# A change to a kernel

A Trainium2 kernel in Tile. Each change is traced through the code before it is run; then its result is given, and at the end why.

## The inputs

From the reference program:

~~~python
D_MODEL = 1024
BATCH = 1
SEQ = 1024
DEPTH = 1
GRID_W = 64
CTX_LEN = 256
NA_HEADS = 8
NA_DH = 64
NA_W = NA_HEADS * NA_DH
NA_KH = 8
NA_KW = 16
GDN_HEADS = 4
GDN_DK = 128
GDN_DV = 128
GDN_W = GDN_HEADS * GDN_DV
GDN_QKV_W = 2 * GDN_HEADS * GDN_DK + GDN_W
GDN_CHUNK = 64
CONV_K = 5
ROPE_AXIS_DIM = GDN_DK // 2
ROPE_BASE = 10000.0
EPS = 1e-6
MIX_W = NA_W + GDN_W
IN_WIDTHS = (NA_W, NA_W, NA_W, NA_W, GDN_QKV_W, GDN_W, 2 * GDN_HEADS, 2 * GDN_HEADS)
IN_DIM = sum(IN_WIDTHS)
IN_SPLITS = tuple(int(s) for s in np.cumsum(IN_WIDTHS)[:-1])
kernel_name = 'hybrid_natten_gdn_diffusion_block'
_drawn_inputs = setup_inputs
def setup_inputs(seed: int = 0) -> dict:
    key = jax.random.key(seed)
    ks = jax.random.split(key, 16)
    f32 = jnp.float32
    nrm = lambda kk, shape, s: jax.random.normal(kk, shape, f32) * s
    x = nrm(ks[0], (BATCH, SEQ, D_MODEL), 1.0)
    c = nrm(ks[1], (BATCH, D_MODEL), 1.0)
    ctx = nrm(ks[2], (BATCH, CTX_LEN, D_MODEL), 1.0)
    c_ctx = nrm(ks[3], (D_MODEL,), 1.0)
    w_ada = nrm(ks[4], (DEPTH, D_MODEL, 3 * D_MODEL), 0.5 * D_MODEL ** -0.5)
    b_ada = nrm(ks[5], (DEPTH, 3 * D_MODEL), 0.01)
    g_pre = 1.0 + nrm(ks[6], (DEPTH, D_MODEL), 0.02)
    g_post = 1.0 + nrm(ks[7], (DEPTH, D_MODEL), 0.02)
    w_in = nrm(ks[8], (DEPTH, D_MODEL, IN_DIM), D_MODEL ** -0.5)
    conv_w = nrm(ks[9], (DEPTH, CONV_K, GDN_QKV_W), CONV_K ** -0.5)
    rpb = nrm(ks[10], (DEPTH, NA_HEADS, 2 * NA_KH - 1, 2 * NA_KW - 1), 0.1)
    A_log = jnp.log(jax.random.uniform(ks[11], (DEPTH, 2, GDN_HEADS), f32, 1.0, 16.0))
    dt = jnp.exp(jax.random.uniform(ks[12], (DEPTH, 2, GDN_HEADS), f32,
                                    math.log(1e-3), math.log(1e-1)))
    dt_bias = dt + jnp.log(-jnp.expm1(-dt))
    gdn_norm_w = 1.0 + nrm(ks[13], (DEPTH, GDN_DV), 0.02)
    w_out = nrm(ks[14], (DEPTH, MIX_W, D_MODEL), MIX_W ** -0.5)
    return {'x': x, 'c': c, 'ctx': ctx, 'c_ctx': c_ctx, 'w_ada': w_ada, 'b_ada': b_ada,
            'g_pre': g_pre, 'g_post': g_post, 'w_in': w_in, 'conv_w': conv_w, 'rpb': rpb,
            'A_log': A_log, 'dt_bias': dt_bias, 'gdn_norm_w': gdn_norm_w, 'w_out': w_out}
def setup_inputs(seed=0):
    import zlib
    import numpy as np
    out = dict(_drawn_inputs(seed))
    spreads = {}
    factors = {'b_ada': 4.821, 'g_pre': 6.551, 'g_post': 8.0, 'rpb': 8.0, 'gdn_norm_w': 8.0}
    for name, (base, spread) in spreads.items():
        noise = np.random.default_rng([zlib.crc32(name.encode()), seed]).standard_normal(out[name].shape)
        drawn = base * np.exp(spread * noise) if base else spread * noise
        out[name] = jnp.asarray(drawn.astype(out[name].dtype))
    for name, factor in factors.items():
        out[name] = (out[name] * factor).astype(out[name].dtype)
    return out
~~~

## The kernel

This version passes the check below. Parts that the changes do not touch are left out, as marked.

~~~python
import math
from contextlib import ExitStack
import ml_dtypes
import numpy as np
import concourse.bass as bass
import concourse.tile as tile
from concourse import mybir
from concourse._compat import with_exitstack
F32 = mybir.dt.float32
F32R = mybir.dt.float32r
I32 = mybir.dt.int32
AF = mybir.ActivationFunctionType
# ... lines 13 to 16 left out
P = 128
D = 1024
# ... lines 19 to 135 left out
class K:
# ... lines 137 to 159 left out
    def setup(self, ctx):
        tc, nc, I = self.tc, self.nc, self.I
        self.cp = ctx.enter_context(tc.tile_pool(name="cp", bufs=1, side="left"))
        self.dp = ctx.enter_context(tc.tile_pool(name="dp", bufs=1, space=DRAM))
# ... lines 164 to 178 left out
    def phase0(self):
# ... lines 180 to 185 left out
        np_, vp, ps = self.np, self.vp, self.ps
# ... lines 187 to 189 left out
        with tc.tile_pool(name="p0", bufs=1, side="right", reuse_waits="tile") as p0:
            nc = self.nc = InOrder(self)
            g0, g1 = [2, 3, 4, 5], [6, 7, 8, 9]
            at = lambda nm, tag, b: ps.tile([P, 512], F32, name=nm, tag=tag, bufs=b)
# ... lines 194 to 300 left out
            def run(g, n):
                for _ in range(n):
                    next(g, None)
# ... lines 304 to 324 left out
            rbt = lambda nm: p0.tile([P, 512], F32, name=f"rb{nm}", tag="rb", bufs=2)
# ... lines 326 to 382 left out
            def load_rows(src, nm, ss, tag, bufs):
                for i in range(src.shape[0] // P):
                    x = p0.tile([P, D], F32, name=f"xr{nm}{i}", tag=tag, bufs=bufs)
                    chain(x, src[i * P:i * P + P, :])
                    nc.scalar.activation(x, x, AF.Square, accum_out=ss[:, i:i + 1])
            def load_t(src, nm, tag, bufs, kk):
                r = []
                for k in range(0, KC, kk):
                    w = p0.tile([P, kk, D // kk], F32, name=f"xt{nm}{k}", tag=tag, bufs=bufs)
# ... lines 392 to 414 left out
            for g in gates:
                next(g)
# ... lines 417 to 446 left out
        self.load(
            bass.AP(gd.tensor, gd.offset, [[SKEW + 1, 16], [16 * SKEW + 31, 8], [1, RPB_LEN]]),
            bass.AP(f.tensor, 0, [[0, 16], [0, 8], [1, RPB_LEN]]))
        self.gate = None
    def res_gate(self, cv, ps, q):
        nc, I = self.nc, self.I
        n = 256 * q
        st = lambda nm: self.wp.tile([P, 512], F32, name=nm, tag="st", bufs=4)
# ... lines 455 to 461 left out
        for k, w in enumerate(wts):
# ... lines 463 to 475 left out
    def load_w(self, pool, c0, n, tag, bufs=(3, 4, 4), halves=2, load=None, ks=None, dst=None, later=None):
# ... lines 477 to 497 left out
    def mm_chan(self, ps, w, hh, hl, t0, n, perm=False, ks=range(KC), first=True):
# ... lines 499 to 511 left out
    def mm_tok(self, ps, w, c0, n, xsel, ks=range(KC)):
# ... lines 513 to 545 left out
    def mm_qk(self, ps, w, i, gr, ks=range(KC), half=None):
# ... lines 547 to 559 left out
                         ks=ks)
    def qk_out(self, p, i, gr, src):
        nc = self.nc
        n, scale, c0 = 512 if gr < 2 else CT, 1.0 if i else 0.125, S * i + 512 * gr
        src, rows = src[:, :n], slice(P * p, P * p + P)
        hi, lo = (self.wp.tile([P, 512], F32R, name=f"s{c}_{'qk'[i]}{p}{gr}", tag="st", bufs=4)[:, :n] for c in "hl")
        kv = lambda v, o: v.rearrange(f"p (n {o}) -> p n c r", r=4, c=64) if i and gr < 2 else v
        nc.scalar.activation(kv(hi, "c r"), kv(src, "r c"), AF.Copy, scale=scale)
        if i:
            nc.vector.tensor_tensor(kv(lo, "c r"), kv(src, "r c"), kv(hi, "c r").bitcast(F32), ALU.subtract)
        else:
            nc.vector.scalar_tensor_tensor(lo, src, scale, hi.bitcast(F32), ALU.mult, ALU.subtract)
        nc.sync.dma_start(self.qk_dram[0, rows, c0:c0 + n], hi.bitcast(F32))
        nc.sync.dma_start(self.qk_dram[1, rows, c0:c0 + n], lo.bitcast(F32))
    def na_proj(self, ap, ps, pairs):
        for p in pairs:
            for i in range(2):
                w = self.load_w(self.wp, 512 * i + P * p, P, f"n{'qk'[i]}{p}")
                for gr in (2, 0, 1)[1 - i:]:
                    pq = ps.tile([P, 512], F32, name=f"p{'qk'[i]}{p}_{gr}", tag="pj", bufs=3)
                    self.mm_qk(pq, w, i, gr)
                    self.qk_out(p, i, gr, pq)
                    yield
            yield from self.gate_proj(ap, ps, p, 1536 + P * p)
    def gate_proj(self, ap, ps, j, c0, w=None):
        nc = self.nc
        w = w or self.load_w(self.wp, c0, P, f"gz{j}")
        for gr in range(2):
            pz = ps.tile([P, 512], F32, name=f"pz{j}_{gr}", tag="pj", bufs=3)
            self.mm_chan(pz, w, self.hh, self.hl, 512 * gr, 512)
            z = self.wp.tile([P, 512], F32, name=f"st_z{j}{gr}", tag="st", bufs=4)
            nc.scalar.activation(z, pz, AF.Tanh, scale=0.5)
            nc.vector.scalar_tensor_tensor(z, z, 1.0, pz, ALU.add, ALU.mult)
            nc.sync.dma_start(self.z_dram[P * j:P * j + P, 512 * gr:512 * gr + 512], z)
            yield
    def na_load(self, na, p):
        nc = self.nc
        if p % 2 == 0:
            na = self.pf
        qk = []
        for hh in range(2):
            r0 = P * p + 64 * hh
            kk = na.tile([P, S + CT], F32, name=f"kk{p}_{hh}", tag=f"kk{hh}")
            for i in range(2):
                self.load(kk[64 * i:64 * i + 64], self.qk_dram[i, r0:r0 + 64, S:])
            qs = []
            for i, c in enumerate("hl"):
                q = na.tile([P, S], F32, name=f"q{c}{p}_{hh}", tag=f"q{c}{hh}")
                for j in range(2):
                    self.load(q[64 * j:64 * j + 64], self.qk_dram[i, r0:r0 + 64, :S])
                qs.append(q)
            qk.append((tuple(q.bitcast(F32R) for q in qs), kk.bitcast(F32R)))
        gd = self.g_dram[:, :]
        gts = []
        for hh in range(2):
            gt = na.tile([P, GW], F32, name=f"gt{p}_{hh}", tag=f"gt{hh}")
            base = RPB_FRONT + (2 * p + hh) * 465 + 3 * 31 + 7
            self.load(gt, bass.AP(gd.tensor, gd.offset + base, [[SKEW, P], [1, GW]]))
            gts.append(gt)
        vv = na.tile([P, 2 * S], F32, name=f"vv{p}", tag="vv").rearrange("p (t n d) -> p t n d", t=4, n=4)
        vd = self.v_dram.rearrange("n c r d -> (c r) n d")
        for ct in range(4):
            c0, n = 4 * KCOL0[ct], 4 * NCOLS[ct]
            self.load(vv[:n, ct], vd[c0:c0 + n, :, P * p:P * p + P])
        return qk, gts, vv
    def pe(self, r):
        if self.last_pe:
            self.order(r, self.last_pe)
        self.last_pe = r.ins.name
    def na_attn(self, na, ps):
        nc = self.nc
        def load(p):
            qk, gts, vv = self.na_pairs.pop(p) if p in self.na_pairs else self.na_load(na, p)
            self.na_first = self.na_first or self.last_load
            self.na_last = self.last_load
            return qk, gts, vv
# ... lines 636 to 641 stand in the diff
        pairs, zs = {0: load(0)}, {}
        for rt in range(2):
            load_z(0, rt)
        units = [(p, rt, ct) for p in range(4) for rt in range(2) for ct in range(4)]
        sums, po, rb, turned, scores = {}, {}, {}, {}, {}
        row = lambda p, rt: zs[p, rt].rearrange("p (a t c) -> p a t c", a=8, t=4)
        def values(j):
            p, rt, ct = units[j]
            if ct == 0:
                po[p, rt] = ps.tile([P, 4, P], F32, name=f"po{p}_{rt}", tag="po", bufs=1)
            self.na_values(p, rt, ct, pairs[p][2], [turned.pop((j, hh)) for hh in range(2)], po[p, rt])
            if ct < 3:
                return
            nc.vector.tensor_tensor(row(p, rt), po[p, rt].rearrange("p t (a c) -> p a t c", a=8), row(p, rt), ALU.mult)
            rs = self.nw.tile([P, 8], F32, name=f"rs{p}_{rt}", tag="rs", bufs=2)
            nc.vector.reciprocal(rs, sums[p, rt].rearrange("p a b -> p (a b)"))
            rb[j] = self.nw.tile([P, 640], F32, name=f"rb{p}_{rt}", tag="pt", bufs=3)[:, :512].rearrange(
                "p (a b) -> p a b", a=8)
            nc.gpsimd.tensor_scalar(rb[j], bc(rs.unsqueeze(2), [P, 8, 64]), 0.5, None, ALU.mult)
        def end(j):
            p, rt, _ = units[j]
            pt = ps.tile([P, 512], F32, name=f"prt{p}_{rt}", tag="po", bufs=1)
            for ct in range(4):
                self.pe(nc.tensor.transpose(pt[:, ct * P:(ct + 1) * P],
                                            rb[j][:, 2 * ct:2 * ct + 2, :].rearrange("p a b -> p (a b)"), self.ident))
            nc.vector.tensor_tensor(row(p, rt), pt.rearrange("p (t a c) -> p a t c", t=4, a=8), row(p, rt), ALU.mult)
            if p < 3:
                self.load(self.m_dram[P * p:P * p + P, 512 * rt:512 * rt + 512], zs[p, rt])
                load_z(p + 1, rt)
            else:
                self.split_m(3, zs[p, rt], 512 * rt)
            if rt == 0:
                return
            if p == 2:
                self.clock += 4
                w = [self.pf.tile([P, n], F32, name=f"early_{t}", tag=t)[:, :D]
                     for t, n in (("qh0", S), ("ql0", S), ("qh1", S), ("ql1", S), ("kk0", S + CT), ("kk1", S + CT))]
                self.split_w(W_ORDER[0], *w[:2])
                self.split_w(W_ORDER[1], *w[2:4])
                self.ms[0] = tuple(v.bitcast(F32R) for v in w[4:])
                self.split_later(self.m_dram[0:P, :], *w[4:])
                self.clock -= 4
        for i in range(2 * len(units) + 3):
            if i < 2 * len(units):
                j, hh = divmod(i, 2)
                p, rt, ct = units[j]
                if (ct, hh) == (0, 0):
                    sums[p, rt] = self.nw.tile([P, 4, 2], F32, name=f"sums{p}_{rt}", tag="sums", bufs=2)
                scores[i] = self.na_scores(ps, p, rt, ct, hh, pairs[p], sums[p, rt])
                if p < 3 and (rt, ct, hh) == (0, 2, 0):
                    self.gate = self.scan_loads
                    pairs[p + 1] = load(p + 1)
                    self.gate = None
            if i >= 3 and i % 2:
                values((i - 3) // 2)
            yield
            if 1 <= i <= 2 * len(units):
                turned[divmod(i - 1, 2)] = self.na_turn(ps, *scores.pop(i - 1))
            if i >= 4 and i % 8 == 2:
                end((i - 4) // 2)
            self.split_piece(1, 2)
            yield
    def split_w(self, k, hi, lo):
        self.wo[k] = (hi.bitcast(F32R), lo.bitcast(F32R))
        self.split_later(self.I["w_out"][k * P:(k + 1) * P, :], hi, lo)
    def split_later(self, src, hi, lo):
        self.pieces.extend((src[:, o:o + 512], hi[:, o:o + 512], lo[:, o:o + 512]) for o in (0, 512))
        self.load_pieces()
    def load_pieces(self):
        while self.pieces and len(self.staged) < 2:
            src, hi, lo = self.pieces.pop(0)
            self.nraw += 1
            raw = self.g3.tile([P, 512], F32, name=f"raw{self.nraw}", tag="wor", bufs=2)
            self.load(raw, src, self.na_last)
            self.staged.append((self.clock, raw, hi, lo))
    def split_piece(self, n=1, wait=0):
        nc = self.nc
        self.clock += 1
        for _ in range(n):
            if not self.staged or self.clock - self.staged[0][0] < wait:
                return
            _, raw, hi, lo = self.staged.pop(0)
            self.order(nc.scalar.copy(hi.bitcast(F32R), raw), self.last_exp)
            nc.gpsimd.tensor_tensor(lo.bitcast(F32R), raw, hi, ALU.subtract)
            self.load_pieces()
    def split_m(self, k, z, o=0):
        nc = self.nc
        if k not in self.ms:
            if k == 3:
                w = self.g3.tile([P, 18, P], F32, name=f"m{k}", tag="kq", bufs=2).rearrange("p t c -> p (t c)")
                w = w[:, :D], w[:, D:2 * D]
            else:
                w = [self.g3.tile([P, 10, P], F32, name=f"m{c}{k}", tag="kt", bufs=2).rearrange("p t c -> p (t c)")[:, :D]
                     for c in "hl"]
            self.ms[k] = tuple(v.bitcast(F32R) for v in w)
        hi, lo = (v[:, o:o + z.shape[1]] for v in self.ms[k])
        nc.scalar.copy(hi, z)
        nc.vector.tensor_tensor(lo, z, hi.bitcast(F32), ALU.subtract)
    def na_scores(self, ps, p, rt, ct, hh, pair, sums):
        nc = self.nc
        u = 4 * rt + ct
        nco = NCOLS[ct]
        n, m = 12 * nco, 4 * nco
        mo = MOFF[(rt, CTYPE[ct])]
        gt = pair[1][hh]
        gv = bass.AP(gt.tensor, gt[:, (4 * (1 - rt)) * 31 + GCOL0[ct]:].offset,
                     [list(gt.ap[0]), [4 * 31, 3], [1, nco], [31, 4]])
        if ct != 2:
            self.gm[hh] = self.gms[self.gmi % 3]
            self.gmi += 1
            r = nc.gpsimd.tensor_tensor(self.gm[hh][:, 384 - n:384].rearrange("p (n c r) -> p n c r", c=nco, r=4), gv,
                                    self.mk[:, mo:mo + n].rearrange("p (n c r) -> p n c r", c=nco, r=4), ALU.add)
            self.last_gm = r.ins.name
        gm = self.gm[hh]
        sc = ps.tile([P, 1024], F32, name=f"sc{p}_{u}_{hh}", tag="sc", bufs=1)
        pl, pc = sc[:, :512], sc[:, 512:768]
        qs, kk = pair[0][hh]
        for i, a in enumerate(qs):
            self.pe(nc.tensor.matmul(pc, a[:, u * P:(u + 1) * P], kk[:, S:S + CT], start=(i == 0), stop=(i == 1)))
        kv = kk[:, 256 * rt:256 * rt + 768].rearrange("p (n f) -> p n f", f=256)[:, :, 4 * KCOL0[ct]:4 * KCOL0[ct] + m]
        for i, a in enumerate(qs):
            self.pe(nc.tensor.matmul(pl[:, 512 - n:].rearrange("p (n f) -> p n f", f=m), a[:, u * P:(u + 1) * P], kv,
                                     start=(i == 0), stop=(i == 1)))
        nm = self.nw.tile([P, 1], F32, name=f"nm{p}_{u}_{hh}", tag="nm", bufs=4)
        pt = self.nw.tile([P, 640], F32, name=f"pt{p}_{u}_{hh}", tag="pt", bufs=3)
        nc.vector.tensor_tensor_reduce(pt[:, 384 - n:], sc[:, 512 - n:768], gm[:, 384 - n:], -1.0, 3.0e38, ALU.add, ALU.min, nm)
# ... lines 768 to 785 stand in the diff
        nc = self.nc
        m = 4 * NCOLS[ct]
        for cc in range(2):
            for hh in (1, 0):
                hb = 64 * hh
                self.pe(nc.tensor.matmul(po[hb:hb + 64, ct, :], self.vcx[:, cc, P * p + hb:P * p + hb + 64],
                                         turned[hh][1][:, cc, :], start=(cc == 0), stop=False, tile_position=(0, hb)))
        for rc in range(3):
            for hh in (1, 0):
                hb = 64 * hh
                self.pe(nc.tensor.matmul(po[hb:hb + 64, ct, :], vv[:m, ct, rt + rc, hb:hb + 64],
                                         turned[hh][0][:m, rc * P:(rc + 1) * P],
                                         start=False, stop=(rc == 2), tile_position=(0, hb)))
    def phase2(self):
        tc, nc, I = self.tc, self.nc, self.I
        ps = self.ps
        with tc.tile_pool(name="cv", bufs=1, side="right", reuse_waits="tile") as cv:
            self.yd = {}
            rope = cv.tile([P, 1536], F32, name="rope")
            nc.sync.dma_start(rope, I["rope"])
            self.ssq = self.cp.tile([P, 4, 8], F32, name="ssq")
            self.fill, self.ready = self.projections(cv), []
            kq, conv, toks = {}, {}, {}
            def step(h, c):
                if c in "QKV":
                    i = "QKV".index(c)
                    conv[c] = self.conv(cv, ps, 4 * i + h, f"{'qkv'[i]}{h}", i > 0)
                elif c == "p":
                    next(self.fill)
                elif c == "G":
                    self.gate_prep(cv, ps)
                elif c == "F":
                    self.delta_front(cv, ps, h, kq[h])
                elif c == "R":
                    self.res_gate(cv, ps, h)
                elif c == "T":
                    toks[h] = self.qk_tok(cv, ps, h, conv["Q"], conv["K"], rope)
                elif c == "B":
                    kq[h] = self.qk_back(cv, ps, h, toks[h])
                else:
                    for t0 in (0, 2, 6):
                        n = 2 if t0 == 0 else 4
                        pt = ps.tile([P, 4, P], F32, name=f"vtp{h}_{t0}", tag="tb", bufs=2)
                        for t in range(t0, t0 + n):
                            nc.tensor.transpose(pt[:, t - t0, :], conv["V"][:, self.col(t):self.col(t) + P], self.ident)
                        vs = self.wp.tile([P, 512], F32, name=f"vs{h}_{t0}", tag="st", bufs=4).rearrange("p (t c) -> p t c", t=4)
                        nc.scalar.activation(vs[:, :n, :], pt[:, :n, :], AF.Copy, scale=0.5)
                        nc.sync.dma_start(self.vt_dram[h][:, t0:t0 + n, :], vs[:, :n, :])
            blocks = iter(())
            for h in range(4):
                for c in "QK":
                    step(h, c)
                    next(blocks, None)
                for _ in blocks:
                    pass
                step(h - 1, "F") if h else step(h, "G")
                if h == 3:
                    blocks = self.inv_pairs(cv)
                for c in ("RVpppTUpB", "RppVTpUBp", "RVTpUpB", "VRppTppUB")[h]:
                    step(h, c)
                    next(blocks, None)
            step(3, "F")
            for _ in blocks:
                pass
    def projections(self, pool):
        for h in range(1, 4):
            yield from self.gate_proj(pool, self.ps, 4 + h, 3584 + P * h)
        yield from self.na_proj(pool, self.ps, [1])
        w = self.load_w(self.wp, [(1024, 264)], 264, "nv0", halves=4)
        for t in range(2, 12, 2):
            self.values(pool, w, 0, [t % 10, t % 10 + 1], 2 if t == 2 else 1)
            yield
        self.ready.append(True)
        yield from self.na_proj(pool, self.ps, [2, 3])
    def conv(self, cv, ps, chunk, tag, has_ctx):
        nc = self.nc
# ... lines 862 to 888 left out
    def qk_tok(self, cv, ps, h, qa, ka, rope):
        nc, col = self.nc, self.col
        toks = []
        for which, acc in ((1, qa), (0, ka)):
# ... lines 893 to 909 left out
            for t0, n, pt, tok in pts:
# ... lines 911 to 913 left out
                if t0:
                    rot = cv.tile([P, 4, P], F32, name=f"rot{h}_{which}{t0}", tag="sr", bufs=2)
                    x5, r5 = (v.rearrange("p t (a s c) -> p (t a) s c", a=2, s=2) for v in (tok, rot))
                    xs = bass.AP(tok.tensor, tok[:, 0, 32:].offset, [list(tok.ap[0]), [64, 8], [-32, 2], [1, 32]])
# ... lines 918 to 938 left out
    def gate_prep(self, vp, ps):
        tc, nc, I = self.tc, self.nc, self.I
        gt = self.gates
        T = lambda nm, pool: pool.tile([P, 4, 2, 10], F32, name=nm)
# ... lines 943 to 994 left out
    def delta_front(self, g3, ps, h, kq):
        nc = self.nc
        gcd = self.gc_dram[:, :]
        for t0 in range(0, 10, 2):
            em = g3.tile([P, 2, 2, P], F32, name=f"em{h}_{t0}", tag="em", bufs=5)
            nc.sync.dma_start(em, bass.AP(gcd.tensor, gcd.offset + (20 * h + t0) * P, [[0, P], [10 * P, 2], [1, 2 * P]]))
# ... lines 1001 to 1016 left out
                for t in (t0, t0 + 1):
                    nc.vector.scalar_tensor_tensor(pm[:, d, t - t0, :], pk[:, t - t0, 0, :], self.nsc[:, h, d, t:t + 1],
                                                   em[:, d, t - t0, :], ALU.mult, ALU.mult)
                if t0:
                    nc.vector.tensor_tensor(qe[:, d], pk[:, :, 1, :], em[:, d], ALU.mult)
                    nc.gpsimd.affine_select(qe[:, d], qe[:, d], [[0, 2], [1 - 2 * d, P]], ALU.is_ge, 0.0, base=0,
                                            channel_multiplier=2 * d - 1)
            nc.sync.dma_start(self.pm_dram[h][:, :, t0:t0 + 2, :], pm)
            if t0:
                nc.sync.dma_start(self.qe_dram[h][:, :, t0 - 2:t0, :], qe)
        ad, pd = self.ab_dram[:, :], self.pm_dram[h][:, :, :, :]
        for b in range(4):
            nc.sync.dma_start(bass.AP(ad.tensor, ad.offset + (80 * h + 20 * b) * 1024, [[32, 32], [1024, 20], [1, 32]]),
                              bass.AP(pd.tensor, pd.offset + 32 * b * (20 * P + 1), [[20 * P, 32], [P, 20], [1, 32]]))
    def inv_load(self, g, ab):
        nc = self.nc
        n = min(120, 320 - 120 * g)
        nc.sync.dma_start(ab[:n], self.ab_dram[120 * g:120 * g + n])
        ab = ab[:n].rearrange("p (a b) -> p a b", a=32)
        return ab
    def inv_groups(self, gs, tile):
        abs_ = [self.inv_load(g, tile(f"ab{g}", S)) for g in gs]
        vbs = [tile(f"vb{g}", S) for g in gs]
        tb = tile(f"tb{gs[0]}", 256 * len(gs))
        yield
        yield from self.inv_blocks(gs, abs_, vbs, [tb[:, 256 * i:256 * i + 256] for i in range(len(gs))])
    def inv_pairs(self, pool):
        nc = self.nc
        ab = pool.tile([P, 2 * S], F32, name="ab", tag="ab")
        tb = pool.tile([P, 480], F32, name="tb", tag="tb")[:120]
        for g in range(2):
            w = self.inv_load(g, ab[:, S * g:S * g + S])
            nc.gpsimd.affine_select(w, w, [[-1, 32], [1, 32]], ALU.is_gt, 0.0, base=0, channel_multiplier=0)
        ab = ab[:120].rearrange("p (g a b) -> p g a b", g=2, a=32)
        nc.gpsimd.memset(bass.AP(ab.tensor, ab.offset, [list(ab.ap[0]), [S, 2], [33, 32]]), 1.0)
        yield
        for m in range(30, 0, -1):
            n = 31 - m
            t3 = tb[:, :2 * m * n].rearrange("p (g a b) -> p g a b", g=2, a=m)
            nc.vector.tensor_tensor(t3, bc(ab[:, :, 0:m, m:m + 1], [120, 2, m, n]), bc(ab[:, :, m:m + 1, m + 1:], [120, 2, m, n]),
                                    ALU.mult)
            nc.vector.tensor_tensor(ab[:, :, 0:m, m + 1:], ab[:, :, 0:m, m + 1:], t3, ALU.add)
            if m % 2 == 0:
                yield
        yield
        for g in range(2):
            self.yd[g] = self.dp.tile([120, 32, 32], F32, name=f"yd{g}")
            nc.sync.dma_start(self.yd[g], ab[:, g])
    def inv_blocks(self, gs, abs_, vbs, tbs):
        nc = self.nc
        vbs = [vb[:ab.shape[0]].rearrange("p (a b) -> p a b", a=32) for ab, vb in zip(abs_, vbs)]
        for vb in vbs:
            vf = vb.rearrange("p a b -> p (a b)")
            nc.gpsimd.memset(vf, 0.0)
            nc.gpsimd.memset(bass.AP(vb.tensor, vf.offset, [list(vf.ap[0]), [33, 32]]), 1.0)
        for m in range(31, 0, -1):
            n = 32 - m
            t3s = [tb[:ab.shape[0], :m * n].rearrange("p (a b) -> p a b", a=m) for ab, tb in zip(abs_, tbs)]
            for ab, vb, t3 in zip(abs_, vbs, t3s):
                r = ab.shape[0]
                nc.vector.tensor_tensor(t3, bc(ab[:, 0:m, m:m + 1], [r, m, n]), bc(vb[:, m:m + 1, m:], [r, m, n]),
                                        ALU.mult)
            for vb, t3 in zip(vbs, t3s):
                nc.vector.tensor_tensor(vb[:, 0:m, m:], vb[:, 0:m, m:], t3, ALU.add)
            if m % 3 == 0:
                yield
        yield
        for g, vb in zip(gs, vbs):
            self.yd[g] = self.dp.tile([vb.shape[0], 32, 32], F32, name=f"yd{g}")
            nc.sync.dma_start(self.yd[g], vb)
    def inv_merge(self, g3, ps, h):
        nc = self.nc
        pm = []
        for d in range(2):
            pool, tag = (g3, f"pm{d}") if h % 2 else (self.pf, f"kk{d}")
            pm.append(pool.tile([P, 10, P], F32, name=f"pmf{h}_{d}", tag=tag))
# ... lines 1093 to 1099 stand in the diff
        vl = self.vls[h % 2]
# ... lines 1101 to 1107 stand in the diff
        vx = self.pf.tile([P, S], F32, name=f"vx{h}", tag="ql1")
        flat = lambda w: w.rearrange("p d t c -> p (d t c)")
        nc.vector.transpose(vx, vl)
        nc.vector.transpose(flat(vd), vx.rearrange("p (j s) -> p s j", s=32)[:, :20])
        nc.vector.transpose(flat(ld), flat(vd))
        cp = nc.scalar.copy
        for b in range(4):
            sl = slice(32 * b, 32 * b + 32)
            cp(tm[0][sl, :, sl], vd[sl, 0])
        yield
        zt = g3.tile([P, 2, 10, 32], F32, name=f"zt{h}", tag="zt", bufs=1)
        for d in range(2):
            pz = ps.tile([P, 10, 32], F32, name=f"tz{h}_{d}", tag="ta", bufs=3)
            for t in range(10):
                for b in (0, 2):
                    s1, s2 = slice(32 * b, 32 * b + 32), slice(32 * b + 32, 32 * b + 64)
                    nc.tensor.matmul(pz[s2, t, :], pm[d][s1, t, s2], ld[s1, d, t, :], start=True, stop=True,
                                     tile_position=(32 * b, 32 * b + 32))
            for b in (0, 2):
                s2 = slice(32 * b + 32, 32 * b + 64)
                nc.scalar.copy(zt[s2, d], pz[s2])
        for b in range(4):
            sl = slice(32 * b, 32 * b + 32)
            cs = slice(32 * (b % 2), 32 * (b % 2) + 32)
            cp(xo[sl, :, cs], ld[sl, 0] if b < 2 else vd[sl, 1])
            nc.gpsimd.tensor_copy(tm[1][sl, :, sl], ld[sl, 1])
        yield
        for d in range(2):
            pu = ps.tile([P, 10, 32], F32, name=f"tu{h}_{d}", tag="tb", bufs=2)
            where = [(r, r + c - 1) for r in (1, 3) for c in (0, 1) if (r, c) != ((3, 1), (1, 0))[d]]
            for t in range(10):
                for r, c in where:
                    s2, sc = slice(32 * r, 32 * r + 32), slice(32 * c, 32 * c + 32)
                    a, b = (zt, vd) if c < r else (vd, zt)
                    nc.tensor.matmul(pu[sc, t, :], a[s2, d, t, :], b[s2, d, t, :], start=True, stop=True,
                                     tile_position=(32 * r, 32 * c))
            for r, c in where:
                sc, so = slice(32 * c, 32 * c + 32), slice(32 * (c ^ 1), 32 * (c ^ 1) + 32)
                dst = tm[d][sc, :, so] if (c < r) == (d == 0) else xo[sc, :, 32:64] if c < r else xo[sc, :, 0:32]
                nc.vector.tensor_copy(dst, pu[sc])
        yield
        z2 = g3.tile([P, 2, 10, 64], F32, name=f"z2{h}", tag="z2", bufs=1)
        A, B = slice(0, 64), slice(64, 128)
        parts = [(d, t0, 5) for d in range(2) for t0 in (0, 5)]
        for d, t0, n in parts:
            pz = ps.tile([P, 8, 64], F32, name=f"tz2{h}_{d}{t0}", tag="ta", bufs=3)
            for t in range(n):
                lo = xo[A, t0 + t, :] if d == 0 else tm[1][A, t0 + t, A]
                nc.tensor.matmul(pz[B, t, :], pm[d][A, t0 + t, B], lo, start=True, stop=True, tile_position=(0, 64))
            nc.scalar.copy(z2[B, d, t0:t0 + n], pz[B, :n])
        yield
        for t0 in (0, 5):
            pus = [ps.tile([P, 8, 64], F32, name=f"tu2{h}_{d}{t0}", tag="tb", bufs=2) for d in range(2)]
            for t in range(5):
                nc.tensor.matmul(pus[0][A, t, :], z2[B, 0, t0 + t, :], tm[0][B, t0 + t, B], start=True, stop=True,
                                 tile_position=(64, 0))
                nc.tensor.matmul(pus[1][B, t, :], xo[B, t0 + t, :], z2[B, 1, t0 + t, :], start=True, stop=True,
                                 tile_position=(64, 64))
            nc.vector.tensor_copy(tm[0][A, t0:t0 + 5, B], pus[0][A, :5])
            nc.vector.tensor_copy(tm[1][B, t0:t0 + 5, A], pus[1][B, :5])
        for d in range(2):
            nc.sync.dma_start(self.tm_dram[h][:, d], tm[d])
        yield
    def delta_load(self, g3, h):
        nc = self.nc
        tl = lambda nm, n, b: g3.tile([P, n, P], F32, name=f"{nm}{h}", tag=nm, bufs=b)
        kq, v, kt_, tm, qe = tl("kq", 18, 2), tl("v", 10, 2), tl("kt", 10, 2), tl("tm", 20, 2), tl("qe", 16, 1)
        for i, (dst, src) in enumerate(((tm, self.tm_dram[h]), (v, self.vt_dram[h]), (kt_, self.kt_dram[h]),
                                        (kq, self.kq_dram[h]), (qe, self.qe_dram[h]))):
            if h or i >= 4:
                self.gate = self.na_first
            self.load(dst, src)
        self.gate = None
        self.scan_loads = self.last_load
        if h == 0:
            fl = lambda t: t.rearrange("p h d t -> p (h d t)")
# ... lines 1184 to 1188 left out
        return kq, v, kt_, *(w.rearrange("p (d t) c -> p d t c", d=2) for w in (tm, qe))
    def delta_scan(self, g3, ps):
# ... lines 1191 to 1194 left out
        for h in range(4):
# ... lines 1196 to 1199 left out
            for i in range(10):
                if i == 3 and h < 3:
                    nxt = self.delta_load(g3, h + 1)
                if (h, i) == (3, 1):
                    w = [g3.tile([P, n, P], F32, name=f"early_{t}", tag=t, bufs=2).rearrange("p t c -> p (t c)")
                         for t, n in (("o", 8), ("tm", 20))]
# ... lines 1206 to 1210 left out
            next(ends)
        yield
        yield from ends
    def delta_step(self, g3, ps, h, i, ts, ops, st, chain, o, seen, ends):
        nc = self.nc
        kq, v, kt_, tm, qe = ops
        po = self.po if i > 2 else None
        nm = [f"{h}_{d}_{t}" for d, t in enumerate(ts)]
        dirs = [(d, t, chain[d]) for d, t in enumerate(ts)]
        y, vn, kd = [], [], []
        for d, t, pa in dirs:
            if i < 9:
                kd.append(g3.tile([P, P], F32, name=f"kd{nm[d]}", tag="kdt", bufs=3))
# ... lines 1224 to 1227 left out
            if d:
                vb = g3.tile([P, P], F32, name=f"vb{nm[d]}", tag="vbt", bufs=2)
# ... lines 1230 to 1232 left out
            if i:
                self.pe(nc.tensor.matmul(pa, kq[:, t, :], st[d], start=True, stop=True))
                y.append(g3.tile([P, P], F32, name=f"y{nm[d]}", tag="yt", bufs=2))
# ... lines 1236 to 1242 left out
        if i == 2:
            next(ends, None)
        if i:
            yield
        if i == 2:
            next(ends, None)
            po = self.po = ps.tile([P, 2, 2, P], F32, name=f"pos{h}", tag="os", bufs=1)
        for d, t, pa in dirs:
            self.pe(nc.tensor.matmul(pa, tm[:, d, t, :], y[d], start=True, stop=True))
            vn.append(g3.tile([P, P], F32, name=f"vn{nm[d]}", tag="vnt", bufs=4))
# ... lines 1253 to 1259 left out
        if i < 9:
            for d, t, pa in dirs:
                self.pe(nc.tensor.matmul(pa, kd[d], vn[d], start=True, stop=True))
                sn = g3.tile([P, P], F32, name=f"s{nm[d]}", tag=f"st{d}", bufs=3)
# ... lines 1264 to 1318 left out
    def phase4(self, p4, ps, last):
        nc, I = self.nc, self.I
        g3 = self.g3
        tl = lambda c, k: p4.tile([P, D], F32, name=f"{c}{k}")
        gt = lambda tag, n: g3.tile([P, n, P], F32, name=f"fin{tag}", tag=tag, bufs=2).rearrange("p t c -> p (t c)")
        late = dict(zip(W_ORDER[5:], [(w[:, :D], w[:, D:2 * D]) for w in (gt("tm", 20), gt("kq", 18))] + [(None, None)]))
        late[W_ORDER[3]] = (self.spare, tl("wl", W_ORDER[3]))
        late[W_ORDER[4]] = (tl("wh", W_ORDER[4]), tl("wl", W_ORDER[4]))
# ... lines 1327 to 1335 left out
        def split_in():
            for i, k in enumerate(ms):
                raw = raws[i % 4]
                mh, ml = (tl(c, k).bitcast(F32R) for c in ("mh", "ml"))
# ... lines 1340 to 1347 left out
        def products(py, t, n, ks, c0=0, cols=512):
# ... lines 1349 to 1355 left out
        for tg in range(0, 8, 4):
# ... lines 1357 to 1366 left out
            if tg == 0:
# ... lines 1368 to 1370 left out
                for _ in range(2):
                    next(parts)
                self.split_piece(2)
                for i, k in enumerate(W_ORDER[:6]):
                    next(parts, None)
# ... lines 1376 to 1379 left out
                    if i == 3:
                        self.split_w(7, g3.tile([P, 8, P], F32, name="wh7", tag="o", bufs=2).rearrange(
                            "p t c -> p (t c)"), tl("wl", 7))
# ... lines 1383 to 1387 left out
                nc.sync.dma_start(ggb, bass.AP(gd.tensor, gd.offset, [[0, P], [1, D]]))
# ... lines 1389 to 1398 left out
                t, n = tn
                for c0 in range(0, 512, LAST if tn == (7, 1) else 512):
                    products(pys[tn], *tn, rest, c0, LAST if tn == (7, 1) else 512)
                if n:
                    self.out_tile(p4, ps, t, [pys[t, n] for n in range(2)], ggb,
                                  *xs[t % 2])
    def out_tile(self, p4, ps, t, py, ggb, x, y):
        nc, I = self.nc, self.I
        nc.sync.dma_start(x, I["x"][t * P:(t + 1) * P, :])
        cuts = [0, 512, 1024] if t < 7 else [0, *range(512, 1025, LAST)]
        parts = [slice(a, b) for a, b in zip(cuts, cuts[1:])]
        ss = p4.tile([P, 4], F32, name=f"yss{t}", tag="yss", bufs=2)
        for i, nn in enumerate(parts):
            src = py[nn.start // 512][:, nn.start % 512:(nn.stop - 1) % 512 + 1]
            sq = y[:, nn] if t < 7 else ps.tile([P, 512], F32, name=f"ysq{i}", tag="tc", bufs=1)[:, :nn.stop - nn.start]
            nc.scalar.activation(sq, src, AF.Square, accum_out=ss[:, i:i + 1])
            nc.vector.tensor_tensor(y[:, nn], src, ggb[:, nn], ALU.mult)
        v = p4.tile([P, 2], F32, name=f"yv{t}", tag="yv", bufs=2)
        nc.gpsimd.tensor_scalar(v[:, 0:1], ss[:, 0:1], D * EPS, None, ALU.add)
        for i in range(1, len(parts)):
            nc.gpsimd.tensor_scalar(v[:, 0:1], ss[:, i:i + 1], v[:, 0:1], None, ALU.add)
        r = v[:, 1:2]
        nc.gpsimd.tensor_tensor(r, v[:, 0:1], self.mhalf, ALU.pow)
        for nn in parts:
            nc.vector.scalar_tensor_tensor(y[:, nn], y[:, nn], r, x[:, nn], ALU.mult, ALU.add)
            nc.sync.dma_start(self.out[t * P:(t + 1) * P, nn], y[:, nn])
    def phase_a2(self):
        tc, ps = self.tc, self.ps
        with tc.tile_pool(name="a2", bufs=1, side="right", reuse_waits="tile") as ap:
            ready = self.ready
            buf = lambda nm, tag, n: self.pf.tile([P, n], F32, name=f"{nm}_{tag}", tag=tag)
            def blocks():
                vv = buf("ab", "vv", 2 * S)
                yield from self.inv_groups((2,), lambda nm, n: buf("tb2", "qh0", n) if n < S else vv[:, :S] if "ab" in nm
                                           else vv[:, S:])
                self.mk = self.pf.tile([P, MTOT], mybir.dt.bfloat16, name="mk")
                self.load(self.mk, self.I["masks"])
                while len(ready) < 4:
                    yield
                self.na_pairs = {0: self.na_load(None, 0)}
                yield
            def merges():
                heads = [self.inv_merge(ap, ps, h) for h in range(4)]
                for c in MERGES.split():
                    h = int(c[0])
                    while c[1:] == "l" and (8 * h + 7) // 12 not in self.yd:
                        yield
                    next(heads[h])
                    if c[1:] == "e":
                        ready.append(h)
                    yield
            pr, gens = self.fill, (blocks(), merges())
            credit = [0.0, 0.0]
            first = True
            for _ in range(4):
                next(pr)
            for _ in pr:
                for i, (g, r) in enumerate(zip(gens, (4, 1.5))):
                    credit[i] += r
                    while credit[i] > 0:
                        if i:
                            with tc.high_priority(offset=200):
                                next(g, None)
                        elif first:
                            first = False
                            with tc.high_priority(offset=300):
                                next(g, None)
                        else:
                            next(g, None)
                        credit[i] -= 1
            for g in gens:
                for _ in g:
                    pass
    def phase_b(self):
        tc = self.tc
        g3 = self.g3
# ... lines 1475 to 1486 stand in the diff
                self.phase4(p4, ps, sc)
    def run(self):
        tc = self.tc
        with ExitStack() as ctx:
            self.setup(ctx)
            dt = lambda nm, shape: self.dp.tile(shape, F32, name=nm)
            self.kq_dram = [dt(f"kq_dram{h}", [P, 18, P]) for h in range(4)]
            self.pm_dram = [dt(f"pm_dram{h}", [P, 2, 10, P]) for h in range(4)]
            self.kt_dram = [dt(f"kt_dram{h}", [P, 10, P]) for h in range(4)]
            self.vt_dram = [dt(f"vt_dram{h}", [P, 10, P]) for h in range(4)]
            self.tm_dram = [dt(f"tm_dram{h}", [P, 2, 10, P]) for h in range(4)]
            self.qe_dram = [dt(f"qe_dram{h}", [P, 2, 8, P]) for h in range(4)]
            self.qk_dram = self.dp.tile([2, 512, S + S + CT], F32, name="qk_dram")
            self.ab_dram = dt("ab_dram", [320, 1024])
            self.z_dram = dt("z_dram", [D, S])
            self.m_dram = dt("m_dram", [D, S])
            with tc.tile_pool(name="np", bufs=1, side="right", reuse_waits="tile") as self.np, ExitStack() as fx:
                with tc.tile_pool(name="wp", bufs=1, side="left", reuse_waits="tile") as self.wp, \
                     tc.tile_pool(name="hp", bufs=1, side="left", reuse_waits="tile") as self.hp, \
                     tc.tile_pool(name="as", bufs=1, space=PSUM, reuse_waits="tile") as self.ps:
                    with tc.tile_pool(name="vp", bufs=1, side="right", reuse_waits="tile") as self.vp:
                        self.phase0()
                    self.phase2()
                    self.pf = fx.enter_context(tc.tile_pool(name="pf", bufs=1, side="right", reuse_waits="tile"))
                    self.phase_a2()
                with tc.tile_pool(name="g3", bufs=1, side="left", reuse_waits="tile") as self.g3:
                    self.phase_b()
@with_exitstack
def hybrid_kernel(ctx, tc, I, out, dbg=None):
    K(tc, I, out, dbg).run()
def kernel(**inputs):
    import concourse.bacc as bacc
    from concourse.bass_utils import run_bass_kernel_spmd
    nc = bacc.Bacc("TRN2", target_bir_lowering=False, num_devices=1)
    arrays = layout_inputs(inputs)
    I = {k: nc.dram_tensor(f"in_{k}", v.shape, mybir.dt.from_np(v.dtype), kind="ExternalInput").ap()
         for k, v in arrays.items()}
    out = nc.dram_tensor("out_y", (S, D), F32, kind="ExternalOutput").ap()
    with tile.TileContext(nc, schedule_with_timeline_sim=True) as tc:
        hybrid_kernel(tc, I, out)
    r = run_bass_kernel_spmd(nc, [{f"in_{k}": v for k, v in arrays.items()}], core_ids=[0])
    return r.results[0]["out_y"].reshape(1, S, D)
~~~

## The check

Each version is built for the chip and then run in the instruction-level simulator with its race detector on. The run must end, and the outputs must be finite and agree with the reference within bounds. A version can fail by a data race, a semaphore race, a deadlock, NaN or inf, wrong values, a read of memory that it has not written, or a refusal by the build. The simulator fills memory that was never written with NaN and refuses most reads of bytes that still belong to an earlier tile. Tile gives a tile its slot at its first write; tiles of one tag take their slots in the order in which the code first writes them, while other ready work may be reordered; a deadlock over slots is found when the kernel is built.

## Change 1, to the kernel above

~~~diff
--- before.py
+++ after.py
@@ -636,6 +636,7 @@
         def load_z(p, rt):
             zs[p, rt] = na.tile([P, 512], F32, name=f"zs{p}_{rt}", tag=f"zs{rt}", bufs=1)
             self.load(zs[p, rt], self.z_dram[P * p:P * p + P, 512 * rt:512 * rt + 512])
+        self.nw_small()
         self.gms, self.gmi = [self.nw.tile([P, 640], F32, name=f"gm{i}") for i in range(3)], 0
         for g in self.gms:
             nc.gpsimd.memset(g[:, 384:], 0.0)
@@ -768,18 +769,22 @@
         self.last_exp = nc.scalar.activation(pt[:, 384 - n:], pt[:, 384 - n:], AF.Exp, bias=nm, scale=-1.0,
                                              accum_out=sums[:, ct, hh:hh + 1]).ins.name
         return f"{p}_{u}_{hh}", m, pt
+    def nw_small(self):
+        self.tcxs = [self.nw.tile([P, 2, P], F32, name=f"tcx{i}") for i in range(3)]
+        self.tls = [self.nw.tile([P, 384], F32, name=f"tl{i}") for i in range(3)]
+        self.turns = 0
     def na_turn(self, ps, nm, m, pt):
         nc = self.nc
         pc = ps.tile([P, 256], F32, name=f"tc{nm}", tag="tc", bufs=1)
         pl = ps.tile([P, 384], F32, name=f"tr{nm}", tag="tr", bufs=1)
         for cc in range(2):
             self.pe(nc.tensor.transpose(pc[:, cc * P:(cc + 1) * P], pt[:, 384 + cc * P:384 + (cc + 1) * P], self.ident))
-        tcx = self.nw.tile([P, 2, P], F32, name=f"tcx{nm}", tag="tcx", bufs=3)
+        tcx, tl = self.tcxs[self.turns % 3], self.tls[self.turns % 3]
+        self.turns += 1
         nc.scalar.copy(tcx.rearrange("p c q -> p (c q)"), pc)
         for rc in range(3):
             self.pe(nc.tensor.transpose(pl[:m, rc * P:(rc + 1) * P], pt[:, 384 + (rc - 3) * m:384 + (rc - 2) * m],
                                         self.ident))
-        tl = self.nw.tile([P, 384], F32, name=f"tl{nm}", tag="tl", bufs=3)
         nc.scalar.copy(tl[:m, :], pl[:m, :])
         return tl, tcx
     def na_values(self, p, rt, ct, vv, turned, po):
@@ -1093,7 +1098,10 @@
             nc.sync.dma_start(pm[d][0:96], self.pm_dram[h][0:96, d])
         if h == 0:
             self.vls = [self.pf.tile([P, S], F32, name=f"vl{i}", tag=f"q{c}") for i, c in enumerate(("l0", "h1"))]
-            self.tms = [g3.tile([P, 10, P], F32, name=f"tm{i}") for i in range(3)]
+            tm0 = g3.tile([P, 10, P], F32, name="tm0")
+        vd, ld = (g3.tile([P, 2, 10, 32], F32, name=f"{c}d{h}", tag=f"{c}d", bufs=2) for c in "vl")
+        if h == 0:
+            self.tms = [tm0] + [g3.tile([P, 10, P], F32, name=f"tm{i}") for i in (1, 2)]
             self.xo = g3.tile([P, 10, 64], F32, name="xo")
             for w in (*self.vls, *self.tms, self.xo):
                 nc.gpsimd.memset(w, 0.0)
@@ -1101,7 +1109,6 @@
         for b in range(4):
             g, i = divmod(8 * h + 2 * b, 12)
             nc.sync.dma_start(vl[32 * b:32 * b + 20], self.yd[g][10 * i:10 * i + 20].rearrange("t j i -> t (j i)"))
-        vd, ld = (g3.tile([P, 2, 10, 32], F32, name=f"{c}d{h}", tag=f"{c}d", bufs=2) for c in "vl")
         xo = self.xo
         tm = [self.tms[h % 2], self.tms[2]]
         yield
@@ -1475,12 +1482,18 @@
         self.wo, self.ms, self.pieces, self.staged, self.clock, self.nraw = {}, {}, [], [], 0, 0
         self.last_pe = None
         with tc.tile_pool(name="bs", bufs=1, space=PSUM, reuse_waits="tile") as ps:
+            ps.tile([P, 512], F32, name="tc_", tag="tc", bufs=1)
             sc = self.delta_scan(g3, ps)
             with tc.tile_pool(name="nw", bufs=1, side="left", reuse_waits="tile") as self.nw, \
                  tc.tile_pool(name="na", bufs=1, side="right", reuse_waits="tile") as na:
                 done = 0
-                for i, _ in enumerate(self.na_attn(na, ps)):
-                    while done < min(118, 1 + max(0, i - 2) * 117 // 127):
+                attn = self.na_attn(na, ps)
+                for i in range(134):
+                    with ExitStack() as early:
+                        if i < 6:
+                            early.enter_context(tc.high_priority(offset=300))
+                        next(attn)
+                    while done < min(118, 1 + max(0, i - 6) * 117 // 123):
                         next(sc)
                         done += 1
             with tc.tile_pool(name="p4", bufs=1, side="right", reuse_waits="tile") as p4:
~~~

### Trace

1. The diff, hunk by hunk.
 - `na_attn` calls `self.nw_small()` before the `gm` tiles are made.
 - `nw_small` makes `tcx0..2` ([P,2,P]) and `tl0..2` ([P,384]) in `nw` and sets `self.turns = 0`. `na_turn` indexes them by `turns % 3` in place of tags `tcx` and `tl` with `bufs=3`.
 - `inv_merge` makes `tm0`, then `vd` and `ld`, then `tm1`, `tm2` and `xo`. The old `vd, ld` line after the DMAs goes.
 - `phase_b` makes a PSUM tile `tc_` with tag `tc`, and keeps no reference to it.
 - The driver calls `next(attn)` 134 times, the first six under `high_priority(offset=300)`. Scan pacing changes from `(i - 2) * 117 // 127` to `(i - 6) * 117 // 123`.

2. Rotation of `tcx` and `tl`. Could turn n+3 be written in code before turn n is consumed? In `na_attn`, trip i makes turn i-1, and `values((i - 3) // 2)` runs on odd i before `na_turn` of that trip.
 - Trip 1 makes turn 0 (slot 0) and trip 2 makes turn 1 (slot 1). Trip 3 consumes turns 0 and 1, then makes turn 2 (slot 2). Trip 4 makes turn 3 in slot 0, whose reader came in trip 3.
 - Middle: trip 33 consumes turns 30 and 31 (slots 0, 1), then makes turn 32 (slot 2). Trip 34 makes turn 33 (slot 0).
 - Last: trip 64 makes turn 63 (slot 0). Trip 65 consumes turns 62 and 63 (slots 2, 0).
 The returned tuple holds tile objects, so `turned[hh][0]` and `turned[hh][1]` still name the right slots. The copy into slot 0 at turn 3 overwrites what the trip 3 matmuls read. These are now one tile's successive accesses, and Tile orders write after read from the tile's access history. No order is lost.

3. Bytes written before they are read. `nc.scalar.copy` fills all of `tcx`, 256 columns from `pc`. `tl[:m, :]` is filled from `pl[:m, :]`, with 3m transposed rows giving 384 columns. `na_values` reads `turned[hh][0][:m, rc * P:(rc + 1) * P]` with `m = 4 * NCOLS[ct]`, the same m for that unit. With persistent tiles, a larger m could find rows left from an older unit. The write of the same turn covers exactly `[:m]`, so no such row is read.

4. Space in `nw`. The old charge was 3 × 1024 bytes for `tcx` and 3 × 1536 for `tl`. The new charge is the same with six names. Would the default tag merge the three tiles into one slot? `self.gms` and `self.tms` are made the same way, and their three tiles have to be alive together, with zeroed regions kept, so names given in a comprehension yield separate slots. Names `tcx0` and `tl0` differ from `tc{nm}` such as `tc0_0_0`.

5. `nw_small` runs inside the first `next(attn)`, and `self.nw` is already bound by the `with`. The first `na_turn` is in trip 1, after `self.turns = 0`. Names are bound in time.

6. `inv_merge`. `vd` and `ld` are made once per head before anything writes them. Their first writers are still the `nc.vector.transpose` calls after the first yield. Slots are taken at first write, so an earlier tile() call holds nothing. Heads interleave by `MERGES`, but the order of first writes per tag is untouched because those lines have not moved. For h=0 the memset loop still covers `*self.vls, *self.tms, self.xo`, and `self.tms` is `[tm0, tm1, tm2]`, so `self.tms[h % 2]` and `self.tms[2]` resolve as before. Only placement may shift, and the pool total is unchanged. A slot overlaying an ended tile waits for that tile's release, which depends on all its accessors.

7. `tc_`. Tag `tc` serves `pc` ([P,256], 1024 bytes) and later `ysq` ([P,512], 2048 bytes), with one buffer. A PSUM tag is padded to a bank, so 512 fp32 costs the one bank already charged. Could the dummy own the only buffer for ever? It is never written and a slot goes at first write, so it takes none. Its release has no accessor to wait for. The first `pc` therefore finds the bank free. Nothing reads `tc_`.

8. The 134 calls. There are 32 units, so the outer loop has 2*32+3 = 67 trips with two yields each, which is 134 yields. The 134th `next` stops at the last yield, and no statement follows the loop. No StopIteration arises and no work is lost. `end` runs at i = 10, 18, ..., 66, giving j = 3, ..., 31. All of these lie before the final yield.

9. Scan pacing. At step 0, `1 + 0` gives one `next(sc)`, as before. The count stays 1 through step 7 and is 2 at step 8. It reaches 118 when (i-6)*117 >= 117*123, at i = 129, the step at which the old formula also does: (127*117)//127 = 117. At i = 133 the `min` holds it at 118. The total is unchanged.

10. Cross edges. Pair 1 is loaded in trip 4, step 8, with `self.gate = self.scan_loads`. Is that set by then? It needs head 0's `delta_load`; the lines before the scan's head loop are left out. `next(sc)` number 1 happens at step 0 in both versions. Between steps 1 and 7 the old version would add more scan steps, but head 1's load is at scan trip 3. `scan_loads` should thus come from the first call; the omitted lines limit certainty. For pair 2 (step 40) the count made before it is 1 + 33*117//123 = 32, against 1 + 37*117//127 = 35 before. Gates always name a load already issued, so they point backward and form no cycle among themselves.

11. The late splits. `end` for p=2, rt=1 is trip 50, step 101. The scan's `(h, i) == (3, 1)` piece falls near the same step, so the pieces queue may be filled in another order. `load_pieces` and `split_piece` carry source and destination in each entry, so the order changes timing and not values. Lines 1206 to 1210 are left out. `m3` takes tag `kq` at trip 58, step 117, long after `kq3`, so order within the tag holds.

12. Priority. Steps 0 to 5 cover the `gm` memsets, z loads, trips 0 to 2 and the first turns. Could a raised instruction take a slot that earlier work needs? Tags `pt`, `nm`, `sums`, `sc`, `tc` and `tr` are all attention's here, and within a tag the first writes keep code order. The PE chain in `pe()` points from each instruction to the previous one, so priority cannot turn it round. PSUM banks of pool `as` still in use hold back `bs` tiles through `reuse_waits="tile"`. Semaphore waits are generated by Tile, not by the kernel.

13. Weighing. No shape, operand engine or dtype changes. The riskiest new access is the ScalarE copy into a reused `tcx`/`tl`; it is closed by `values` preceding the turn that reuses the slot, together with Tile's tracked write after read. The remaining doubt is how the builder treats the unwritten `tc_` and whether raised priorities upset slot order; the printed lines show no cycle. The forecast is that this version passes.

Verdict before the run: it passes the check (chance of passing: 84 in 100).

### Result

The version passed the check.

## Why change 1 passed

A near version read memory that it had not written, or went out of bounds:

~~~text
RuntimeError: Attempt to read data for sbuf tensor m3_8509 (id: 1189) accessed memory that's potentially conflicting with
  - kq2_6770 (line 1180, id: 849)
~~~

From that version to this one:

~~~diff
--- before.py
+++ after.py
@@ -1489,5 +1489,5 @@
                 done = 0
                 attn = self.na_attn(na, ps)
-                for i in range(131):
+                for i in range(134):
                     with ExitStack() as early:
                         if i < 6:
~~~

The place most easily broken is the fixed trip count in the driver. `na_attn` loops `for i in range(2 * len(units) + 3)`. With 32 units that is 67 trips of two yields, or 134 yields. The last call that writes attention's own result is `end((i - 4) // 2)` at i = 66, which is `end(31)`. It sits between yields 133 and 134, so only the 134th `next(attn)` runs it. For p = 3, rt = 1 it calls `self.split_m(3, zs[p, rt], 512 * rt)`, which writes columns 512 to 1023 of the two halves of `m3`.

`for i in range(134):` reaches that call. The replaced `enumerate(self.na_attn(na, ps))` reached it by exhausting the generator.

The near version's `range(131)` stops at the first yield of trip 65. `end(27)` had already written columns 0 to 511, so `m3` had its slot in tag `kq` with `bufs=2`. Tiles `kq0` to `kq3` precede it, so it takes over the slot of `kq2`. The unwritten half still held `kq2`, which is the pair the message names. The reader is likely the final products; those lines are left out.

The deciding rule, that most reads of bytes that still belong to an earlier tile are refused, is the checker's, confirmed by the message; the count comes from the code.

The trace in hindsight. The forecast was right. Step 8 decided it: 67 trips, 134 yields, and `end` at i = 66 before the last yield all recount correctly. Step 11 also has the first write of `m3` at step 117. Step 13 names the `tcx`/`tl` reuse as the riskiest access; that closes soundly in step 2, but the near version's run shows the trip count was the fragile place.

Step 4 inferred the separate slots from sibling code. Steps 10 and 11 leaned on left-out scan lines. The pass settles for this build the doubts over the unwritten `tc_`, the comprehension names and the raised priorities; it settles nothing about the chip.

To carry over. When a loop that exhausts a generator becomes a fixed number of `next` calls, count the yields and find which call runs the last write, since work after the last reached yield silently disappears.
